# A change to a kernel

A Trainium2 kernel in Tile. Each change is traced through the code before it is run; then its result is given, and at the end why.

## The inputs

From the reference program:

~~~python
D_MODEL = 2048
BATCH = 1
SEQ = 256
DEPTH = 1
MLA_HEADS = 16
MLA_Q_LORA = 512
MLA_KV_LORA = 512
MLA_NOPE_DIM = 128
MLA_ROPE_DIM = 64
MLA_V_DIM = 128
ROPE_THETA = 10000.0
Q_BLOCK = 128
HGRN_HEADS = 16
HGRN_EXPAND = 128
HGRN_HEAD_DIM = D_MODEL // HGRN_HEADS
HGRN_CHUNK = 64
D_FF = 5632
MACARON_SCALE = 0.5
NORM_EPS = 1e-6
MLA_WIDTH = MLA_HEADS * MLA_V_DIM
HGRN_KEY_WIDTH = HGRN_HEADS * HGRN_EXPAND
HGRN_VAL_WIDTH = HGRN_HEADS * HGRN_HEAD_DIM
IN_SPLITS = (MLA_Q_LORA, MLA_KV_LORA, MLA_ROPE_DIM, HGRN_KEY_WIDTH, HGRN_KEY_WIDTH,
             HGRN_VAL_WIDTH, HGRN_VAL_WIDTH, D_MODEL, D_MODEL)
IN_COLS = 13376
kernel_name = "hybrid_mla_hgrn2_macaron_sandwich"
_drawn_inputs = setup_inputs
def setup_inputs(seed: int = 0) -> dict:
    key = jax.random.key(seed)
    ks = jax.random.split(key, 28)
    def w(k, shape, fan_in):
        return jax.random.normal(k, shape, jnp.float32) * (fan_in ** -0.5)
    def gain(k, shape):
        return 1.0 + 0.05 * jax.random.normal(k, shape, jnp.float32)
    x = jax.random.normal(ks[0], (BATCH, SEQ, D_MODEL), jnp.float32)
    offsets = jax.random.randint(ks[1], (BATCH, 1), 0, 4096, dtype=jnp.int32)
    positions = offsets + jnp.arange(SEQ, dtype=jnp.int32)[None, :]
    return {
        "x": x,
        "positions": positions,
        "ffn1_norm_pre": gain(ks[2], (DEPTH, D_MODEL)),
        "ffn1_w_gate": w(ks[3], (DEPTH, D_MODEL, D_FF), D_MODEL),
        "ffn1_w_up": w(ks[4], (DEPTH, D_MODEL, D_FF), D_MODEL),
        "ffn1_w_down": w(ks[5], (DEPTH, D_FF, D_MODEL), D_FF),
        "ffn1_norm_post": gain(ks[6], (DEPTH, D_MODEL)),
        "mix_norm_pre": gain(ks[7], (DEPTH, D_MODEL)),
        "w_in": w(ks[8], (DEPTH, D_MODEL, IN_COLS), D_MODEL),
        "mla_q_norm": gain(ks[9], (DEPTH, MLA_Q_LORA)),
        "mla_w_q_up": w(ks[10], (DEPTH, MLA_Q_LORA, MLA_HEADS * (MLA_NOPE_DIM + MLA_ROPE_DIM)), MLA_Q_LORA),
        "mla_kv_norm": gain(ks[11], (DEPTH, MLA_KV_LORA)),
        "mla_w_kv_up": w(ks[12], (DEPTH, MLA_KV_LORA, MLA_HEADS * (MLA_NOPE_DIM + MLA_V_DIM)), MLA_KV_LORA),
        "mla_w_o": w(ks[13], (DEPTH, MLA_WIDTH, D_MODEL), MLA_WIDTH),
        "hgrn_lb_logits": 0.5 * jax.random.normal(ks[14], (DEPTH + 1, HGRN_KEY_WIDTH), jnp.float32),
        "hgrn_out_norm": gain(ks[15], (DEPTH, HGRN_HEAD_DIM)),
        "hgrn_w_o": w(ks[16], (DEPTH, HGRN_VAL_WIDTH, D_MODEL), HGRN_VAL_WIDTH),
        "w_out": w(ks[17], (DEPTH, D_MODEL, D_MODEL), D_MODEL),
        "mix_norm_post": gain(ks[18], (DEPTH, D_MODEL)),
        "ffn2_norm_pre": gain(ks[19], (DEPTH, D_MODEL)),
        "ffn2_w_gate": w(ks[20], (DEPTH, D_MODEL, D_FF), D_MODEL),
        "ffn2_w_up": w(ks[21], (DEPTH, D_MODEL, D_FF), D_MODEL),
        "ffn2_w_down": w(ks[22], (DEPTH, D_FF, D_MODEL), D_FF),
        "ffn2_norm_post": gain(ks[23], (DEPTH, D_MODEL)),
    }
def setup_inputs(seed=0):
    import zlib
    import numpy as np
    out = dict(_drawn_inputs(seed))
    spreads = {}
    factors = {'mla_q_norm': 5.985,
     'mla_kv_norm': 3.943,
     'ffn2_norm_post': 3.655,
     'hgrn_lb_logits': 6.996,
     'hgrn_out_norm': 8.0}
    for name, (base, spread) in spreads.items():
        noise = np.random.default_rng([zlib.crc32(name.encode()), seed]).standard_normal(out[name].shape)
        drawn = base * np.exp(spread * noise) if base else spread * noise
        out[name] = __import__('jax').numpy.asarray(drawn.astype(out[name].dtype))
    for name, factor in factors.items():
        out[name] = (out[name] * factor).astype(out[name].dtype)
    return out
~~~

## The kernel

This version passes the check below.

~~~python
from contextlib import ExitStack
import numpy as np
import concourse.bass as bass
import concourse.tile as tile
from concourse import mybir
from concourse._compat import with_exitstack
F32 = mybir.dt.float32
F32R = mybir.dt.float32r
BF16 = mybir.dt.bfloat16
I32 = mybir.dt.int32
AF = mybir.ActivationFunctionType
ALU = mybir.AluOpType
AX = mybir.AxisListType
PSUM = bass.MemoryType.PSUM
DRAM = bass.MemoryType.DRAM
P = 128
T = 256
NT = 2
D = 2048
KD = D // P
FF = 5632
KF = FF // P
FF_N = 512
LORA = 512
KL = LORA // P
NH = 16
ROPE = 64
HALF = ROPE // 2
EPS = 1e-6
QK_SCALE = float(192 ** -0.5)
F_MIN = float(2.0 ** -31)
LEVELS = (8, 16, 32, 64)
TWO_PI = 2.0 * np.pi
MAGIC = 1.5 * 2.0 ** 23
def _two_pi_parts():
    parts, rest = [], TWO_PI
    for _ in range(4):
        step = 2.0 ** (np.floor(np.log2(rest)) - 11)
        c = np.floor(rest / step) * step
        parts.append(float(c))
        rest -= c
    parts.append(float(np.float32(rest)))
    return parts
class Ops:
    def __init__(self, ctx, tc, a):
        self.tc, self.nc, self.a = tc, tc.nc, a
        self.const = ctx.enter_context(tc.tile_pool(name="const", bufs=1))
        self.wp = ctx.enter_context(tc.tile_pool(name="wp", bufs=1))
        self.small = ctx.enter_context(tc.tile_pool(name="small", bufs=4))
        self.hp = ctx.enter_context(tc.tile_pool(name="hp", bufs=1))
        self.mm = ctx.enter_context(tc.tile_pool(name="mm", bufs=2, space=PSUM))
        self.tp = ctx.enter_context(tc.tile_pool(name="tp", bufs=2, space=PSUM))
        self.sp = ctx.enter_context(tc.tile_pool(name="sp", bufs=2, space=PSUM))
        self.dram = ctx.enter_context(tc.tile_pool(name="dram", bufs=1, space=DRAM))
        self.slots = KF // 4
        self.early = []
        self.mhalf = self.const.tile([P, 8], F32, name="mhalf")
        self.nc.vector.memset(self.mhalf, -0.5)
        self.ident = self.const.tile([P, P], F32, name="ident")
    def fetch(self, src):
        raw = self.wp.tile([P, 1024], F32, name="raw", bufs=4)
        self.nc.sync.dma_start(out=raw, in_=src)
        return raw
    def load_w(self, src, pool=None):
        nc = self.nc
        raw = self.early.pop(0) if self.early else self.fetch(src)
        if pool is None:
            hi = self.wp.tile([P, 1024], F32R, name="whi", bufs=4)
            lo = self.wp.tile([P, 1024], F32R, name="wlo", bufs=4)
        else:
            both = pool.tile([P, 2, 1024], F32R, name="wpair", tag="s8", bufs=self.slots)
            hi, lo = both[:, 0], both[:, 1]
        nc.scalar.copy(out=hi, in_=raw)
        nc.vector.tensor_tensor(out=lo, in0=raw, in1=hi.bitcast(F32), op=ALU.subtract)
        return hi, lo
    def gemm_t(self, w, act, kt):
        nc = self.nc
        ps = self.mm.tile([P, 2, 512], F32, name="mm")
        for g in range(kt // 4):
            hi, lo = self.load_w(w[g])
            for i in range(4):
                k = g * 4 + i
                for j in range(2):
                    c = slice(i * 256 + j * P, i * 256 + (j + 1) * P)
                    both = act(k)
                    if k == 0:
                        nc.tensor.matmul(ps[:, j], hi[:, c], both, start=True, stop=False)
                        nc.tensor.matmul(ps[:, j, 0:T], lo[:, c], both[:, 0], start=False, stop=False)
                    else:
                        nc.tensor.matmul(ps[:, j, 0:T], lo[:, c], both[:, 0], start=False, stop=False)
                        nc.tensor.matmul(ps[:, j], hi[:, c], both, start=False, stop=k == kt - 1)
        return ps
    def total(self, out, ps):
        self.nc.scalar.copy(out=out, in_=ps[:, :, T:512])
        self.nc.vector.tensor_tensor(out=out, in0=out, in1=ps[:, :, 0:T], op=ALU.add)
    def _tok(self, ps, hi, lo, act, k, kt, i, n, tt):
        nc = self.nc
        r, c, both, o = slice(tt * P, (tt + 1) * P), slice(i * n, (i + 1) * n), act(k), ps[tt][:, 0:n]
        nc.tensor.matmul(o, both[:, 0, r], hi[:, c], start=k == 0, stop=False)
        nc.tensor.matmul(o, both[:, 0, r], lo[:, c], start=False, stop=False)
        nc.tensor.matmul(o, both[:, 1, r], hi[:, c], start=False, stop=k == kt - 1)
    def gemm_n(self, w, act, kt, n=512, late=0, pool=None, own=0, between=None):
        kg = 1024 // n
        banks = self.mm.tile([P, 2, 512], F32, name="mm")
        ps = [banks[:, 0], self.mm.tile([P, 2, 512], F32, name="mm")[:, 1] if late else banks[:, 1]]
        held = []
        for g in range(kt // kg):
            hold = g * kg >= kt - late
            hi, lo = self.load_w(w[g], pool if hold and g * kg >= kt - late + own * kg else None)
            for i in range(kg):
                k = g * kg + i
                self._tok(ps, hi, lo, act, k, kt, i, n, 0)
                if hold:
                    held.append((hi, lo, k, i))
                else:
                    self._tok(ps, hi, lo, act, k, kt, i, n, 1)
        if between is not None:
            between(ps)
        for hi, lo, k, i in held:
            self._tok(ps, hi, lo, act, k, kt, i, n, 1)
        return ps if late else banks
    def split(self, dst_hi, dst_lo, src):
        self.nc.scalar.copy(out=dst_hi, in_=src)
        self.nc.vector.tensor_tensor(out=dst_lo, in0=src, in1=dst_hi.bitcast(F32), op=ALU.subtract)
    def square_sum(self, acc, src):
        junk = self.small.tile([P, 512], BF16, name="junk", bufs=1)
        self.nc.scalar.activation(out=junk[:, 0:src.shape[-1]], in_=src, func=AF.Square, accum_out=acc)
    def rstd_of(self, ssq, n, width, half=False):
        f = 4.0 if half else 1.0
        ms = self.small.tile([P, n], F32, name="ms")
        self.nc.vector.tensor_scalar(out=ms, in0=ssq, scalar1=f / width, scalar2=f * EPS, op0=ALU.mult, op1=ALU.add)
        r = self.small.tile([P, n], F32, name="rs")
        self.nc.gpsimd.tensor_tensor(out=r, in0=ms, in1=self.mhalf[:, 0:n], op=ALU.pow)
        return r
    def row_rstd(self, ssq, half=False):
        s = self.small.tile([P, 1], F32, name="sum4")
        self.nc.vector.tensor_reduce(out=s, in_=ssq, axis=AX.X, op=ALU.add)
        return self.rstd_of(s, 1, D, half)
    def ssq4(self):
        return self.small.tile([P, 4], F32, name="ssq4", bufs=8)
    def bcast(self, name, c):
        w = self.small.tile([P, 512], F32, name="wbc", bufs=4)
        self.nc.sync.dma_start(out=w, in_=self.a[name][:, c * 512:(c + 1) * 512].broadcast_to([P, 512]))
        return w
    def transposed(self, src, act, c, tt):
        pt = self.tp.tile([P, 4, P], F32, name="tp")
        for i in range(4):
            self.nc.tensor.transpose(out=pt[:, i], in_=src[:, i * P:(i + 1) * P], identity=self.ident)
        r = slice(tt * P, (tt + 1) * P)
        self.split(act[:, 0, c * 4:c * 4 + 4, r], act[:, 1, c * 4:c * 4 + 4, r], pt)
    def prenorm(self, x, ssq, wname, act, tt, ws=None):
        rstd = self.row_rstd(ssq)
        for c in range(4):
            w = ws[c] if ws else self.bcast(wname, c)
            xn = self.small.tile([P, 512], F32, name="xn", bufs=2)
            self.nc.vector.scalar_tensor_tensor(out=xn, in0=x[:, c * 512:(c + 1) * 512], scalar=rstd, in1=w,
                                                op0=ALU.mult, op1=ALU.mult)
            self.transposed(xn, act, c, tt)
    def weighted(self, ps, c, z, yssq, wname):
        self.square_sum(yssq[:, c:c + 1], ps)
        w = self.bcast(wname, c)
        self.nc.vector.tensor_tensor(out=z[:, c * 512:(c + 1) * 512], in0=ps, in1=w, op=ALU.mult)
    def residual(self, x, z, yssq, half, done):
        rstd = self.row_rstd(yssq, half)
        for c in range(4):
            cs = slice(c * 512, (c + 1) * 512)
            self.nc.vector.scalar_tensor_tensor(out=x[:, cs], in0=z[:, cs], scalar=rstd, in1=x[:, cs],
                                                op0=ALU.mult, op1=ALU.add)
            done(c, cs)
    def closing(self, w, act, kt, late, own, pool, post, half, x_src, x_dst, nxt):
        z = [pool.tile([P, D], F32, name=f"z{tt}") for tt in range(NT)]
        yssq = [self.ssq4() for _ in range(NT)]
        for c in range(3):
            ps = self.gemm_n(w[c], act, kt)
            for tt in range(NT):
                self.weighted(ps[:, tt], c, z[tt], yssq[tt], post)
        x = [pool.tile([P, D], F32, name="x", tag="s8", bufs=self.slots) for tt in range(NT)]
        for tt in range(NT):
            self.nc.sync.dma_start(out=x[tt], in_=x_src[tt])
        def end(ps, tt):
            self.weighted(ps[tt], 3, z[tt], yssq[tt], post)
            ssq = self.ssq4()
            def done(c, cs):
                if nxt[0]:
                    self.square_sum(ssq[:, c:c + 1], x[tt][:, cs])
                self.nc.sync.dma_start(out=x_dst[tt, :, cs], in_=x[tt][:, cs])
            self.residual(x[tt], z[tt], yssq[tt], half, done)
            if nxt[0]:
                self.prenorm(x[tt], ssq, nxt[0], nxt[1], tt)
        ps = self.gemm_n(w[3], act, kt, late=late, pool=pool, own=own, between=lambda ps: end(ps, 0))
        end(ps, 1)
@with_exitstack
def layer_kernel(ctx, tc, a, out):
    nc = tc.nc
    V, S, G = nc.vector, nc.scalar, nc.gpsimd
    ops = Ops(ctx, tc, a)
    x_mid = [ops.dram.tile([NT, P, D], F32, name=f"x_mid{i}") for i in range(2)]
    def operand(name):
        t = ops.hp.tile([P, 2, KD, T], F32R, name=name, tag="H")
        return t, lambda k: t[:, :, k, :]
    def ffn(n, act, fp, x_src, x_dst, nxt):
        at = [fp.tile([P, 2, 4, T], F32R, name="at", tag="s8", bufs=ops.slots) for _ in range(KF // 4)]
        wg, wu = a[f"ffn{n}_w_gate"], a[f"ffn{n}_w_up"]
        pg = ops.gemm_n(a[f"ffn{n}_w_gate0"], act, KD, late=KD, pool=fp, own=4)
        pu = ops.gemm_n(a[f"ffn{n}_w_up0"], act, KD, late=KD, pool=fp, own=4)
        for tt in range(NT):
            sg = ops.small.tile([P, 512], F32, name="xn", bufs=2)
            S.activation(out=sg, in_=pg[tt], func=AF.Silu)
            V.tensor_tensor(out=sg, in0=sg, in1=pu[tt], op=ALU.mult)
            ops.transposed(sg, at[0], 0, tt)
        for c in range((FF - FF_N) // 256):
            pg = ops.gemm_t(wg[c], act, KD)
            sg = fp.tile([P, 2, T], F32, name="sg", bufs=2)
            ops.total(sg, pg)
            S.activation(out=sg, in_=sg, func=AF.Silu)
            pu = ops.gemm_t(wu[c], act, KD)
            su = ops.small.tile([P, 2, T], F32, name="m", bufs=2)
            ops.total(su, pu)
            V.tensor_tensor(out=sg, in0=sg, in1=su, op=ALU.mult)
            k = FF_N // P + 2 * c
            t, i = at[k // 4], k % 4
            ops.split(t[:, 0, i:i + 2], t[:, 1, i:i + 2], sg)
        new = operand(f"after{n}") if nxt else (None, None)
        ops.closing(a[f"ffn{n}_w_down"], lambda k: at[k // 4][:, :, k % 4, :], KF, 16, 3, fp,
                    f"ffn{n}_norm_post", True, x_src, x_dst, (nxt, new[0]))
        return new
    def fpool(n):
        return tc.tile_pool(name=f"ffn{n}", bufs=1, reuse_waits="tile")
    with fpool(1) as fp:
        h1, act = operand("h1")
        x0 = [fp.tile([P, D], F32, name="x", tag="s8", bufs=ops.slots) for _ in range(NT)]
        ssq = [ops.ssq4() for _ in range(NT)]
        def load_x(tt):
            for c in range(4):
                cs = slice(c * 512, (c + 1) * 512)
                nc.sync.dma_start(out=x0[tt][:, cs], in_=a["x"][tt, :, cs])
        load_x(0)
        nc.sync.dma_start(out=ops.ident, in_=a["ident"])
        ws = [ops.bcast("ffn1_norm_pre", c) for c in range(4)]
        ops.early = [ops.fetch(a["ffn1_w_gate0"][g]) for g in range(2)]
        load_x(1)
        for tt in range(NT):
            for c in range(4):
                ops.square_sum(ssq[tt][:, c:c + 1], x0[tt][:, c * 512:(c + 1) * 512])
            ops.prenorm(x0[tt], ssq[tt], None, h1, tt, ws)
        hm, h = ffn(1, act, fp, a["x"], x_mid[0], "mix_norm_pre")
        c_q = ops.gemm_n(a["w_cq"][0], h, KD, late=KD, pool=fp, own=4)
    mix = ExitStack()
    mx = mix.enter_context(tc.tile_pool(name="mix", bufs=1, reuse_waits="tile"))
    ga = mx.tile([P, KD, T], F32, name="ga")
    def gate_a(c):
        pg = ops.gemm_t(a["w_ga"][c], h, KD)
        g = ga[:, 2 * c:2 * c + 2]
        ops.total(g, pg)
        S.activation(out=g, in_=g, func=AF.Sigmoid)
    def gate_b(c):
        pg = ops.gemm_t(a["w_gb"][c], h, KD)
        t = gbp.tile([P, 2, T], F32, name="gb", bufs=3)
        ops.total(t, pg)
        S.activation(out=t, in_=t, func=AF.Sigmoid)
        return t
    oa = mx.tile([P, 2, NH, T], F32R, name="oa", tag="o")
    with tc.tile_pool(name="mla", bufs=1, reuse_waits="tile") as mp:
        mla(ops, mp, c_q, hm, h, oa, gate_a)
    gate_a(6)
    gate_a(7)
    for c in range(8):
        py = ops.gemm_t(a["mla_w_o"][c], lambda k: oa[:, :, k, :], KD)
        m = ops.small.tile([P, 2, T], F32, name="m", bufs=2)
        ops.total(m, py)
        g = ga[:, 2 * c:2 * c + 2]
        G.tensor_tensor(out=g, in0=g, in1=m, op=ALU.mult)
    ob = mx.tile([P, 2, NH, T], F32R, name="ob", tag="o")
    gbp = mix.enter_context(tc.tile_pool(name="gbp", bufs=3, reuse_waits="tile"))
    with tc.tile_pool(name="hgrn", bufs=1, reuse_waits="tile") as gp:
        hgrn(ops, gp, h, ob)
    with tc.tile_pool(name="mg", bufs=1, side="right", reuse_waits="tile") as mgp:
        mg = mgp.tile([P, 2, KD, T], F32R, name="mg")
        gts = [gate_b(0), gate_b(1)]
        for c in range(8):
            if c < 6:
                gts.append(gate_b(c + 2))
            py = ops.gemm_t(a["hgrn_w_o"][c], lambda k: ob[:, :, k, :], KD)
            m = ops.small.tile([P, 2, T], F32, name="m", bufs=2)
            cs = slice(2 * c, 2 * c + 2)
            ops.total(m, py)
            G.tensor_tensor(out=m, in0=m, in1=gts[c], op=ALU.mult)
            G.tensor_tensor(out=m, in0=m, in1=ga[:, cs], op=ALU.add)
            ops.split(mg[:, 0, cs], mg[:, 1, cs], m)
        mix.close()
        h2, act = operand("h2")
        with tc.tile_pool(name="yp", bufs=1, reuse_waits="tile") as yp:
            ops.slots = 7
            ops.closing(a["w_out"], lambda k: mg[:, :, k, :], KD, 16, 3, yp, "mix_norm_post", False,
                        x_mid[0], x_mid[1], ("ffn2_norm_pre", h2))
    ops.slots = KF // 4
    with fpool(2) as fp:
        ffn(2, act, fp, x_mid[1], out, None)
def rope_tables(ops, pool):
    nc, a = ops.nc, ops.a
    V, S = nc.vector, nc.scalar
    pos_i = pool.tile([P, NT], I32, name="pos_i")
    nc.sync.dma_start(out=pos_i, in_=a["positions"])
    pos = pool.tile([P, NT], F32, name="pos")
    V.tensor_copy(out=pos, in_=pos_i)
    freq = pool.tile([P, HALF], F32, name="freq")
    nc.sync.dma_start(out=freq, in_=a["inv_freq"].broadcast_to([P, HALF]))
    n = NT * HALF
    ang = pool.tile([P, n], F32, name="ang")
    for tt in range(NT):
        V.tensor_scalar(out=ang[:, tt * HALF:(tt + 1) * HALF], in0=freq, scalar1=pos[:, tt:tt + 1],
                        scalar2=None, op0=ALU.mult)
    def nearest(dst, src, step):
        V.tensor_scalar(out=dst, in0=src, scalar1=MAGIC * step, scalar2=MAGIC * step, op0=ALU.add, op1=ALU.subtract)
    turns = pool.tile([P, n], F32, name="turns")
    parts = [pool.tile([P, n], F32, name=f"part{i}") for i in range(3)]
    for use in ((2, 1, 0), (0,)):
        V.tensor_scalar(out=turns, in0=ang, scalar1=1.0 / TWO_PI, scalar2=None, op0=ALU.mult)
        for i in use:
            nearest(parts[i], turns, 2.0 ** (10 * i))
            if i:
                V.tensor_tensor(out=turns, in0=turns, in1=parts[i], op=ALU.subtract)
        for c in _two_pi_parts():
            for i in use:
                V.scalar_tensor_tensor(out=ang, in0=parts[i], scalar=-c, in1=ang, op0=ALU.mult, op1=ALU.add)
    V.tensor_scalar(out=ang, in0=ang, scalar1=3.1415925, scalar2=-3.1415925, op0=ALU.min, op1=ALU.max)
    sin = pool.tile([P, NT, HALF], F32, name="sin")
    cos = pool.tile([P, NT, HALF], F32, name="cos")
    S.activation(out=sin.rearrange("p a b -> p (a b)"), in_=ang, func=AF.Sin)
    S.activation(out=turns, in_=ang, func=AF.Sin, scale=0.5)
    V.tensor_tensor(out=turns, in0=turns, in1=turns, op=ALU.mult)
    V.tensor_scalar(out=cos.rearrange("p a b -> p (a b)"), in0=turns, scalar1=-2.0, scalar2=1.0, op0=ALU.mult,
                    op1=ALU.add)
    return cos, sin
def mla(ops, mp, c_q, hm, h, oa, gate):
    nc, a, small, tp, sp, ident = ops.nc, ops.a, ops.small, ops.tp, ops.sp, ops.ident
    V, S, G = nc.vector, nc.scalar, nc.gpsimd
    def latent(ps, name, norm):
        w = ops.bcast(norm, 0)
        res = mp.tile([P, 2, KL, T], F32R, name=name)
        for tt in range(NT):
            ssq = small.tile([P, 1], F32, name="cssq")
            y = ps[tt] if isinstance(ps, list) else ps[:, tt]
            ops.square_sum(ssq, y)
            rstd = ops.rstd_of(ssq, 1, LORA)
            cn = small.tile([P, LORA], F32, name="xn", bufs=2)
            V.scalar_tensor_tensor(out=cn, in0=y, scalar=rstd, in1=w, op0=ALU.mult, op1=ALU.mult)
            ops.transposed(cn, res, 0, tt)
        return lambda k: res[:, :, k, :]
    def rope(dst, src, tt, n):
        s1, s2 = src[:, :, 0:HALF], src[:, :, HALF:ROPE]
        cb = cos[:, tt].unsqueeze(1).broadcast_to([P, n, HALF])
        sb = sin[:, tt].unsqueeze(1).broadcast_to([P, n, HALF])
        t1 = mp.tile([P, n, HALF], F32, name="rt", bufs=2)
        V.tensor_tensor(out=dst[:, :, 0:HALF], in0=s1, in1=cb, op=ALU.mult)
        V.tensor_tensor(out=t1, in0=s2, in1=sb, op=ALU.mult)
        G.tensor_tensor(out=dst[:, :, 0:HALF], in0=dst[:, :, 0:HALF], in1=t1, op=ALU.subtract)
        t2 = mp.tile([P, n, HALF], F32, name="rt", bufs=2)
        V.tensor_tensor(out=dst[:, :, HALF:ROPE], in0=s1, in1=sb, op=ALU.mult)
        V.tensor_tensor(out=t2, in0=s2, in1=cb, op=ALU.mult)
        G.tensor_tensor(out=dst[:, :, HALF:ROPE], in0=dst[:, :, HALF:ROPE], in1=t2, op=ALU.add)
    cos, sin = rope_tables(ops, mp)
    amask = mp.tile([P, 3, P], F32, name="amask")
    nc.sync.dma_start(out=amask, in_=a["amask"])
    cq = latent(c_q, "cqT", "mla_q_norm")
    ckv = latent(ops.gemm_n(a["w_ckv"][0], h, KD), "ckvT", "mla_kv_norm")
    hi, lo = ops.load_w(a["w_krope"][0])
    ps = ops.mm.tile([P, 2, 512], F32, name="mm")
    for k in range(KD):
        c = slice(k * ROPE, (k + 1) * ROPE)
        o = ps[0:ROPE, 0, 0:T]
        nc.tensor.matmul(o, hi[:, c], hm[:, 0, k, :], start=k == 0, stop=False)
        nc.tensor.matmul(o, hi[:, c], hm[:, 1, k, :], start=False, stop=False)
        nc.tensor.matmul(o, lo[:, c], hm[:, 0, k, :], start=False, stop=k == KD - 1)
    krt = mp.tile([ROPE, T], F32, name="krt")
    V.tensor_copy(out=krt, in_=ps[0:ROPE, 0, 0:T])
    gate(0)
    kr = mp.tile([P, NT, 2, ROPE], F32, name="kr")
    pt = tp.tile([P, 4, P], F32, name="tp")
    for tt in range(NT):
        nc.tensor.transpose(out=pt[:, tt, 0:ROPE], in_=krt[:, tt * P:(tt + 1) * P], identity=ident[0:ROPE, 0:ROPE])
    for tt in range(NT):
        rope(kr[:, tt, 0:1], pt[:, tt, 0:ROPE].unsqueeze(1), tt, 1)
        V.tensor_copy(out=kr[:, tt, 1], in_=kr[:, tt, 0])
    krT = mp.tile([P, T], F32, name="krT")
    pt = tp.tile([P, 4, P], F32, name="tp")
    for tt in range(NT):
        nc.tensor.transpose(out=pt[:, tt], in_=kr[:, tt].rearrange("p a b -> p (a b)"), identity=ident)
    V.tensor_copy(out=krT, in_=pt[:, 0:2].rearrange("p a b -> p (a b)"))
    qrT = mp.tile([P, NH // 2, T], F32, name="qrT")
    def q_rope(c):
        ps = ops.gemm_n(a["w_q_rope"][c], cq, KL)
        for tt in range(NT):
            qr = small.tile([P, 8, ROPE], F32, name="xn", bufs=2)
            rope(qr, ps[:, tt].rearrange("p (a b) -> p a b", b=ROPE), tt, 8)
            pt = tp.tile([P, 4, P], F32, name="tp")
            for i in range(4):
                nc.tensor.transpose(out=pt[:, i], in_=qr[:, 2 * i:2 * i + 2].rearrange("p a b -> p (a b)"),
                                    identity=ident)
            S.copy(out=qrT[:, 4 * c:4 * c + 4, tt * P:(tt + 1) * P], in_=pt)
    def heads_in(pair):
        qn = mp.tile([P, 2, T], F32, name="qn", bufs=3)
        ops.total(qn, ops.gemm_t(a["w_q_nope"][pair], cq, KL))
        kn = mp.tile([P, 2, T], F32, name="kn", bufs=3)
        ops.total(kn, ops.gemm_t(a["w_k_nope"][pair], ckv, KL))
        ps = ops.gemm_n(a["w_v"][pair], ckv, KL, n=256)
        v = mp.tile([P, NT, 256], F32, name="v", bufs=3)
        S.copy(out=v, in_=ps[:, :, 0:256])
        return pair, qn, kn, v
    def attend(pair, qn, kn, v):
        po = tp.tile([P, 2, T], F32, name="tp")
        for j in range(2):
            b = slice(j * ROPE, (j + 1) * ROPE)
            ps = sp.tile([P, 3, P], F32, name="sp")
            for qt in range(2):
                n = (qt + 1) * P
                q = slice(qt * P, (qt + 1) * P)
                o = ps[:, qt:qt + qt + 1].rearrange("p a b -> p (a b)")
                nc.tensor.matmul(o, qn[:, j, q], kn[:, j, 0:n], start=True, stop=False)
                nc.tensor.matmul(o, qrT[b, pair, q], krT[b, 0:n], start=False, stop=True)
            s = mp.tile([P, 3, P], F32, name="s", bufs=3)
            V.scalar_tensor_tensor(out=s, in0=ps, scalar=QK_SCALE, in1=amask, op0=ALU.mult, op1=ALU.add)
            neg = small.tile([P, 2], F32, name="neg")
            V.tensor_reduce(out=neg[:, 0:1], in_=s[:, 0], axis=AX.X, op=ALU.max)
            V.tensor_reduce(out=neg[:, 1:2], in_=s[:, 1:3].rearrange("p a b -> p (a b)"), axis=AX.X, op=ALU.max)
            V.tensor_scalar(out=neg, in0=neg, scalar1=-1.0, scalar2=None, op0=ALU.mult)
            den = small.tile([P, 2], F32, name="den")
            S.activation(out=s[:, 0], in_=s[:, 0], func=AF.Exp, bias=neg[:, 0:1], accum_out=den[:, 0:1])
            S.activation(out=s[:, 1:3], in_=s[:, 1:3], func=AF.Exp, bias=neg[:, 1:2], accum_out=den[:, 1:2])
            inv = small.tile([P, 2], F32, name="inv")
            V.reciprocal(out=inv, in_=den)
            V.tensor_scalar(out=s[:, 0], in0=s[:, 0], scalar1=inv[:, 0:1], scalar2=None, op0=ALU.mult)
            V.tensor_scalar(out=s[:, 1:3], in0=s[:, 1:3], scalar1=inv[:, 1:2], scalar2=None, op0=ALU.mult)
            pt = sp.tile([P, 3, P], F32, name="sp")
            for b3 in range(3):
                nc.tensor.transpose(out=pt[:, b3], in_=s[:, b3], identity=ident)
            pT = mp.tile([P, 3, P], F32, name="pT", bufs=2)
            S.copy(out=pT, in_=pt)
            hd = j * P
            nc.tensor.matmul(po[:, j], v[:, 0, hd:hd + P], pT[:, 0:2].rearrange("p a b -> p (a b)"),
                             start=True, stop=False)
            nc.tensor.matmul(po[:, j, P:T], v[:, 1, hd:hd + P], pT[:, 2], start=False, stop=True)
        ops.split(oa[:, 0, 2 * pair:2 * pair + 2], oa[:, 1, 2 * pair:2 * pair + 2], po)
    q_rope(0)
    nxt = heads_in(0)
    gate(1)
    q_rope(1)
    for pair in range(8):
        cur = nxt
        if pair < 7:
            nxt = heads_in(pair + 1)
        attend(*cur)
        if pair % 2 == 0:
            gate(2 + pair // 2)
def hgrn(ops, gp, h, ob):
    nc, a, small, tp, sp, ident = ops.nc, ops.a, ops.small, ops.tp, ops.sp, ops.ident
    V, S, G = nc.vector, nc.scalar, nc.gpsimd
    nlev = len(LEVELS) + 1
    masks = gp.tile([P, nlev, 2, P], I32, name="masks")
    nc.sync.dma_start(out=masks, in_=a["hmask"])
    onw = gp.tile([P, P], F32, name="onw")
    nc.sync.dma_start(out=onw, in_=a["hgrn_out_norm"].broadcast_to([P, P]))
    lg = gp.tile([P, 2, NH], F32, name="lg")
    nc.sync.dma_start(out=lg, in_=a["hgrn_lb_logits"])
    mxl = gp.tile([P, NH], F32, name="mxl")
    V.tensor_tensor(out=mxl, in0=lg[:, 0], in1=lg[:, 1], op=ALU.max)
    for i in range(2):
        V.tensor_tensor(out=lg[:, i], in0=lg[:, i], in1=mxl, op=ALU.subtract)
    S.activation(out=lg, in_=lg, func=AF.Exp)
    V.tensor_tensor(out=mxl, in0=lg[:, 0], in1=lg[:, 1], op=ALU.add)
    V.reciprocal(out=mxl, in_=mxl)
    lb = gp.tile([P, NH], F32, name="lb")
    V.tensor_tensor(out=lb, in0=lg[:, 0], in1=mxl, op=ALU.mult)
    lb1 = gp.tile([P, NH], F32, name="lb1")
    V.tensor_scalar(out=lb1, in0=lb, scalar1=-1.0, scalar2=1.0, op0=ALU.mult, op1=ALU.add)
    def pair_in(pr):
        tmp = lambda: gp.tile([P, 2, 2, P], F32, name="tmp", bufs=2)
        def total(t, ps):
            o = t.rearrange("p t j n -> p j t n")
            half = lambda s: ps[:, :, s * T:(s + 1) * T].rearrange("p j (t n) -> p j t n", n=P)
            S.copy(out=o, in_=half(1))
            V.tensor_tensor(out=o, in0=o, in1=half(0), op=ALU.add)
        q = gp.tile([P, 2, 2, P], F32, name="q", bufs=2)
        sg = tmp()
        total(q, ops.gemm_t(a["w_hq"][pr], h, KD))
        S.activation(out=sg, in_=q, func=AF.Sigmoid)
        V.tensor_tensor(out=q, in0=q, in1=sg, op=ALU.mult)
        f = gp.tile([P, 2, 2, P], F32, name="f", bufs=2)
        sf = tmp()
        total(sf, ops.gemm_t(a["w_hf"][pr], h, KD))
        S.activation(out=sf, in_=sf, func=AF.Sigmoid)
        for j in range(2):
            c = slice(2 * pr + j, 2 * pr + j + 1)
            G.tensor_scalar(out=f[:, :, j], in0=sf[:, :, j], scalar1=lb1[:, c], scalar2=lb[:, c], op0=ALU.mult,
                            op1=ALU.add)
        k = gp.tile([P, 2, 2, P], F32, name="k", bufs=2)
        G.tensor_scalar(out=k, in0=f, scalar1=-1.0, scalar2=1.0, op0=ALU.mult, op1=ALU.add)
        G.tensor_scalar(out=f, in0=f, scalar1=F_MIN, scalar2=None, op0=ALU.max)
        ps = ops.gemm_n(a["w_hi"][pr], h, KD, n=256)
        v = gp.tile([P, NT, 256], F32, name="hv", bufs=2)
        S.copy(out=v, in_=ps[:, :, 0:256])
        ps = ops.gemm_n(a["w_hg"][pr], h, KD, n=256)
        gt = gp.tile([P, NT, 256], F32, name="hg", bufs=2)
        S.activation(out=gt, in_=ps[:, :, 0:256], func=AF.Sigmoid)
        V.tensor_tensor(out=gt, in0=gt, in1=ps[:, :, 0:256], op=ALU.mult)
        gv = gt.rearrange("p t (c b) -> p (t c) b", b=P)
        G.tensor_tensor(out=gv, in0=gv, in1=onw.unsqueeze(1).broadcast_to([P, 4, P]), op=ALU.mult)
        return pr, q, f, k, v, gt
    def view(t, start, dims):
        return bass.AP(t.tensor, t.offset + start, [list(t.ap[0])] + [list(d) for d in dims])
    def scan(pr, q, f, k, v, gt):
        pre = f
        suf = gp.tile([P, 2, 2, P], F32, name="suf")
        sT = gp.tile([P, 2, 2, P], F32, name="sT", bufs=2)
        cT = gp.tile([P, 2, P], F32, name="cT", bufs=2)
        G.memset(sT, 0.0)
        G.memset(suf, 1.0)
        def part(t, n, early):
            a0, a1 = (0, n) if early else (n, 0)
            return view(t, a0, [[256 + a1 - a0, 2], [2 * n, 128 // n], [1, n]])
        def ends(t, n, early):
            a0, a1 = (n - 1, n) if early else (2 * n - 1, 0)
            return view(t, a0, [[256 + a1 - a0, 2], [2 * n, 128 // n], [0, n]])
        def halves(t, n, tt, early):
            off = n if early == bool(tt) else 0
            return view(t, 256 * tt + off, [[2 * n, 128 // n], [1, n]])
        def placed(t, n, tt, early):
            off = n if early == bool(tt) else 0
            return view(t, off, [[2 * n, 128 // n], [1, n]])
        def double(n):
            V.tensor_tensor(out=part(suf, n, True), in0=part(suf, n, True), in1=ends(pre, n, False), op=ALU.mult)
            V.tensor_tensor(out=part(pre, n, False), in0=part(pre, n, False), in1=ends(pre, n, True), op=ALU.mult)
        def pick(lev, ps):
            m = masks[:, lev].unsqueeze(2).broadcast_to([P, 2, 2, P])
            V.copy_predicated(sT, m, ps)
        double(1)
        double(2)
        A = gp.tile([P, 2, 2, P], F32, name="A8")
        B = gp.tile([P, 2, 2, P], F32, name="B8")
        inv = gp.tile([P, 2, 2, P], F32, name="inv")
        n = 4
        V.reciprocal(out=part(inv, n, True), in_=part(suf, n, True))
        V.reciprocal(out=part(inv, n, False), in_=part(pre, n, False))
        V.tensor_tensor(out=part(A, n, True), in0=part(q, n, True), in1=part(inv, n, True), op=ALU.mult)
        V.tensor_tensor(out=part(A, n, False), in0=part(q, n, False), in1=part(pre, n, False), op=ALU.mult)
        V.tensor_tensor(out=part(B, n, True), in0=part(k, n, True), in1=part(suf, n, True), op=ALU.mult)
        V.tensor_tensor(out=part(B, n, False), in0=part(k, n, False), in1=part(inv, n, False), op=ALU.mult)
        ps = sp.tile([P, 2, 2, P], F32, name="sp")
        for tt in range(NT):
            for j in range(2):
                nc.tensor.matmul(ps[:, tt, j], B[:, tt, j], A[:, tt, j], start=True, stop=True)
        pick(0, ps)
        double(4)
        for i, n in enumerate(LEVELS):
            A = gp.tile([P, 2, P], F32, name="A", bufs=3)
            B = gp.tile([P, 2, P], F32, name="B", bufs=3)
            for tt in range(NT):
                V.tensor_tensor(out=placed(A, n, tt, False), in0=halves(q, n, tt, False), in1=halves(pre, n, tt, False),
                                op=ALU.mult)
                V.tensor_tensor(out=placed(B, n, tt, True), in0=halves(k, n, tt, True), in1=halves(suf, n, tt, True),
                                op=ALU.mult)
            ps = sp.tile([P, 2, 2, P], F32, name="sp")
            for j in range(2):
                nc.tensor.matmul(ps[:, 0, j], B[:, j], A[:, j], start=True, stop=True)
            pick(i + 1, ps[:, 0:1].broadcast_to([P, 2, 2, P]))
            double(n)
        V.tensor_tensor(out=q[:, 1], in0=q[:, 1], in1=pre[:, 1], op=ALU.mult)
        V.tensor_tensor(out=k[:, 0], in0=k[:, 0], in1=suf[:, 0], op=ALU.mult)
        ps = sp.tile([P, 2, 2, P], F32, name="sp")
        for j in range(2):
            nc.tensor.matmul(ps[:, 0, j], k[:, 0, j], q[:, 1, j], start=True, stop=True)
        S.copy(out=cT, in_=ps[:, 0])
        po = tp.tile([P, 4, P], F32, name="tp")
        ssq = small.tile([P, 4], F32, name="ossq")
        for j in range(2):
            hs = slice(j * P, (j + 1) * P)
            nc.tensor.matmul(po[:, 2 * j], sT[:, 0, j], v[:, 0, hs], start=True, stop=True)
            nc.tensor.matmul(po[:, 2 * j + 1], sT[:, 1, j], v[:, 1, hs], start=True, stop=False)
            nc.tensor.matmul(po[:, 2 * j + 1], cT[:, j], v[:, 0, hs], start=False, stop=True)
        for u in range(4):
            ops.square_sum(ssq[:, u:u + 1], po[:, u])
        rstd = ops.rstd_of(ssq, 4, P)
        on = small.tile([P, 4, P], F32, name="xn", bufs=2)
        V.tensor_tensor(out=on, in0=po, in1=rstd.unsqueeze(2).broadcast_to([P, 4, P]), op=ALU.mult)
        for j in range(2):
            V.tensor_tensor(out=on[:, 2 * j:2 * j + 2], in0=on[:, 2 * j:2 * j + 2], in1=gt[:, :, j * P:(j + 1) * P],
                            op=ALU.mult)
        pt = tp.tile([P, 4, P], F32, name="tp")
        for u in range(4):
            nc.tensor.transpose(out=pt[:, u], in_=on[:, u], identity=ident)
        o = pt.rearrange("p (j t) b -> p j (t b)", j=2)
        ops.split(ob[:, 0, 2 * pr:2 * pr + 2], ob[:, 1, 2 * pr:2 * pr + 2], o)
    pend = None
    for pr in range(8):
        new = pair_in(pr)
        if pend is not None:
            scan(*pend)
        pend = new
    scan(*pend)
def _tiles(w, cols, group):
    k, c = w.shape
    return np.ascontiguousarray(
        w.reshape(k // (group * P), group, P, c // cols, cols).transpose(3, 0, 2, 1, 4)
    ).reshape(c // cols, k // (group * P), P, group * cols)
def _tokens(x):
    return np.concatenate([x[:P], x[P:][::-1]])
def _layout(i):
    i = {k: np.asarray(v) for k, v in i.items()}
    f = {}
    f["x"] = _tokens(i["x"].reshape(T, D)).reshape(NT, P, D)
    f["positions"] = _tokens(i["positions"].reshape(T)).reshape(NT, P).T.astype(np.int32, copy=False)
    for n in (1, 2):
        for u in ("gate", "up"):
            w = i[f"ffn{n}_w_{u}"][0]
            f[f"ffn{n}_w_{u}0"] = _tiles(w[:, :FF_N], 512, 2)[0]
            f[f"ffn{n}_w_{u}"] = _tiles(w[:, FF_N:], 256, 4)
        f[f"ffn{n}_w_down"] = _tiles(i[f"ffn{n}_w_down"][0], 512, 2)
        f[f"ffn{n}_norm_pre"] = i[f"ffn{n}_norm_pre"]
        f[f"ffn{n}_norm_post"] = i[f"ffn{n}_norm_post"]
    for name in ("mix_norm_pre", "mix_norm_post", "mla_q_norm", "mla_kv_norm", "hgrn_out_norm"):
        f[name] = i[name]
    w = i["w_in"][0]
    f["w_cq"] = _tiles(w[:, 0:512], 512, 2)
    f["w_ckv"] = _tiles(w[:, 512:1024], 512, 2)
    f["w_krope"] = _tiles(w[:, 1024:1088], ROPE, 16)[0]
    s = 1088
    for name in ("w_hq", "w_hf", "w_hi", "w_hg", "w_ga", "w_gb"):
        f[name] = _tiles(w[:, s:s + D], 256, 4)
        s += D
    qu = i["mla_w_q_up"][0].reshape(LORA, NH, 192)
    f["w_q_nope"] = _tiles(qu[:, :, :128].reshape(LORA, -1), 256, 4)
    f["w_q_rope"] = _tiles(qu[:, :, 128:].reshape(LORA, -1), 512, 2)
    ku = i["mla_w_kv_up"][0].reshape(LORA, NH, 256)
    f["w_k_nope"] = _tiles(ku[:, :, :128].reshape(LORA, -1), 256, 4)
    f["w_v"] = _tiles(ku[:, :, 128:].reshape(LORA, -1), 256, 4)
    f["mla_w_o"] = _tiles(i["mla_w_o"][0], 256, 4)
    f["hgrn_w_o"] = _tiles(i["hgrn_w_o"][0], 256, 4)
    f["w_out"] = _tiles(i["w_out"][0], 512, 2)
    f["hgrn_lb_logits"] = i["hgrn_lb_logits"].reshape(2, NH, P).transpose(2, 0, 1)
    f["ident"] = np.eye(P, dtype=np.float32)
    f["inv_freq"] = (10000.0 ** (-np.arange(HALF) / HALF)).astype(np.float32)[None]
    r, c = np.arange(P)[:, None], np.arange(P)[None]
    seen = lambda m: np.where(m, 0.0, -1e30).astype(np.float32)
    f["amask"] = np.stack([seen(c <= r), seen(c + r >= 0), seen(c >= r)], 1)
    m = [np.stack([(r // 8 == c // 8) & (r <= c), (r // 8 == c // 8) & (r >= c)], 1)]
    for n in LEVELS:
        same = (r // (2 * n) == c // (2 * n)) & (r // n != c // n)
        m.append(np.stack([same & (r < c), same & (r > c)], 1))
    f["hmask"] = np.stack(m, 1).astype(np.int32)
    return f
def kernel(**inputs):
    import concourse.bacc as bacc
    from concourse.bass_utils import run_bass_kernel_spmd
    nc = bacc.Bacc("TRN2", target_bir_lowering=False, num_devices=1)
    arrays, aps = {}, {}
    for name, arr in _layout(inputs).items():
        arr = np.ascontiguousarray(arr)
        arrays["in_" + name] = arr
        aps[name] = nc.dram_tensor("in_" + name, arr.shape, mybir.dt.from_np(arr.dtype), kind="ExternalInput").ap()
    out = nc.dram_tensor("out", (NT, P, D), F32, kind="ExternalOutput").ap()
    with tile.TileContext(nc) as tc:
        layer_kernel(tc, aps, out)
    r = run_bass_kernel_spmd(nc, [arrays], core_ids=[0])
    return _tokens(r.results[0]["out"].reshape(T, D)).reshape(1, T, D)
~~~

## The check

Each version is built for the chip and then run in the instruction-level simulator with its race detector on. The run must end, and the outputs must be finite and agree with the reference within bounds. A version can fail by a data race, a semaphore race, a deadlock, NaN or inf, wrong values, a read of memory that it has not written, or a refusal by the build. The simulator fills memory that was never written with NaN and refuses most reads of bytes that still belong to an earlier tile. Tile gives a tile its slot at its first write; tiles of one tag take their slots in the order in which the code first writes them, while other ready work may be reordered; a deadlock over slots is found when the kernel is built.

## Change 1, to the kernel above

~~~diff
--- before.py
+++ after.py
@@ -30,6 +30,9 @@
 QK_SCALE = float(192 ** -0.5)
 F_MIN = float(2.0 ** -31)
 LEVELS = (8, 16, 32, 64)
+AHEAD = 400
+HOOK = 0.7
+NEXT = -0.3
 TWO_PI = 2.0 * np.pi
 MAGIC = 1.5 * 2.0 ** 23
 def _two_pi_parts():
@@ -99,14 +102,19 @@
         nc.tensor.matmul(o, both[:, 0, r], hi[:, c], start=k == 0, stop=False)
         nc.tensor.matmul(o, both[:, 0, r], lo[:, c], start=False, stop=False)
         nc.tensor.matmul(o, both[:, 1, r], hi[:, c], start=False, stop=k == kt - 1)
-    def gemm_n(self, w, act, kt, n=512, late=0, pool=None, own=0, between=None):
+    def gemm_n(self, w, act, kt, n=512, late=0, pool=None, own=0, hooks=()):
         kg = 1024 // n
         banks = self.mm.tile([P, 2, 512], F32, name="mm")
         ps = [banks[:, 0], self.mm.tile([P, 2, 512], F32, name="mm")[:, 1] if late else banks[:, 1]]
         held = []
+        hooks = list(hooks)
+        def call(at):
+            while hooks and hooks[0][0] <= at:
+                hooks.pop(0)[1](ps)
         for g in range(kt // kg):
             hold = g * kg >= kt - late
             hi, lo = self.load_w(w[g], pool if hold and g * kg >= kt - late + own * kg else None)
+            call(g * kg / kt - 1)
             for i in range(kg):
                 k = g * kg + i
                 self._tok(ps, hi, lo, act, k, kt, i, n, 0)
@@ -114,10 +122,10 @@
                     held.append((hi, lo, k, i))
                 else:
                     self._tok(ps, hi, lo, act, k, kt, i, n, 1)
-        if between is not None:
-            between(ps)
-        for hi, lo, k, i in held:
+        for m, (hi, lo, k, i) in enumerate(held):
+            call(m / len(held))
             self._tok(ps, hi, lo, act, k, kt, i, n, 1)
+        call(1)
         return ps if late else banks
     def split(self, dst_hi, dst_lo, src):
         self.nc.scalar.copy(out=dst_hi, in_=src)
@@ -147,14 +155,19 @@
         for i in range(4):
             self.nc.tensor.transpose(out=pt[:, i], in_=src[:, i * P:(i + 1) * P], identity=self.ident)
         r = slice(tt * P, (tt + 1) * P)
-        self.split(act[:, 0, c * 4:c * 4 + 4, r], act[:, 1, c * 4:c * 4 + 4, r], pt)
+        with self.ahead():
+            self.split(act[:, 0, c * 4:c * 4 + 4, r], act[:, 1, c * 4:c * 4 + 4, r], pt)
+    def ahead(self):
+        return self.tc.high_priority(AHEAD)
     def prenorm(self, x, ssq, wname, act, tt, ws=None):
-        rstd = self.row_rstd(ssq)
+        with self.ahead():
+            rstd = self.row_rstd(ssq)
         for c in range(4):
-            w = ws[c] if ws else self.bcast(wname, c)
-            xn = self.small.tile([P, 512], F32, name="xn", bufs=2)
-            self.nc.vector.scalar_tensor_tensor(out=xn, in0=x[:, c * 512:(c + 1) * 512], scalar=rstd, in1=w,
-                                                op0=ALU.mult, op1=ALU.mult)
+            with self.ahead():
+                w = ws[c] if ws else self.bcast(wname, c)
+                xn = self.small.tile([P, 512], F32, name="xn", bufs=2)
+                self.nc.vector.scalar_tensor_tensor(out=xn, in0=x[:, c * 512:(c + 1) * 512], scalar=rstd, in1=w,
+                                                    op0=ALU.mult, op1=ALU.mult)
             self.transposed(xn, act, c, tt)
     def weighted(self, ps, c, z, yssq, wname):
         self.square_sum(yssq[:, c:c + 1], ps)
@@ -185,10 +198,12 @@
                     self.square_sum(ssq[:, c:c + 1], x[tt][:, cs])
                 self.nc.sync.dma_start(out=x_dst[tt, :, cs], in_=x[tt][:, cs])
             self.residual(x[tt], z[tt], yssq[tt], half, done)
-            if nxt[0]:
-                self.prenorm(x[tt], ssq, nxt[0], nxt[1], tt)
-        ps = self.gemm_n(w[3], act, kt, late=late, pool=pool, own=own, between=lambda ps: end(ps, 0))
+            ends.append(lambda _: self.prenorm(x[tt], ssq, nxt[0], nxt[1], tt) if nxt[0] else None)
+        ends = []
+        ps = self.gemm_n(w[3], act, kt, late=late, pool=pool, own=own,
+                         hooks=[(0, lambda ps: end(ps, 0)), (HOOK, lambda ps: ends[0](ps))])
         end(ps, 1)
+        return [(NEXT, ends[1])]
 @with_exitstack
 def layer_kernel(ctx, tc, a, out):
     nc = tc.nc
@@ -198,10 +213,10 @@
     def operand(name):
         t = ops.hp.tile([P, 2, KD, T], F32R, name=name, tag="H")
         return t, lambda k: t[:, :, k, :]
-    def ffn(n, act, fp, x_src, x_dst, nxt):
+    def ffn(n, act, fp, x_src, x_dst, nxt, hooks=()):
         at = [fp.tile([P, 2, 4, T], F32R, name="at", tag="s8", bufs=ops.slots) for _ in range(KF // 4)]
         wg, wu = a[f"ffn{n}_w_gate"], a[f"ffn{n}_w_up"]
-        pg = ops.gemm_n(a[f"ffn{n}_w_gate0"], act, KD, late=KD, pool=fp, own=4)
+        pg = ops.gemm_n(a[f"ffn{n}_w_gate0"], act, KD, late=KD, pool=fp, own=4, hooks=hooks)
         pu = ops.gemm_n(a[f"ffn{n}_w_up0"], act, KD, late=KD, pool=fp, own=4)
         for tt in range(NT):
             sg = ops.small.tile([P, 512], F32, name="xn", bufs=2)
@@ -221,9 +236,9 @@
             t, i = at[k // 4], k % 4
             ops.split(t[:, 0, i:i + 2], t[:, 1, i:i + 2], sg)
         new = operand(f"after{n}") if nxt else (None, None)
-        ops.closing(a[f"ffn{n}_w_down"], lambda k: at[k // 4][:, :, k % 4, :], KF, 16, 3, fp,
+        hooks = ops.closing(a[f"ffn{n}_w_down"], lambda k: at[k // 4][:, :, k % 4, :], KF, 16, 3, fp,
                     f"ffn{n}_norm_post", True, x_src, x_dst, (nxt, new[0]))
-        return new
+        return *new, hooks
     def fpool(n):
         return tc.tile_pool(name=f"ffn{n}", bufs=1, reuse_waits="tile")
     with fpool(1) as fp:
@@ -243,8 +258,8 @@
             for c in range(4):
                 ops.square_sum(ssq[tt][:, c:c + 1], x0[tt][:, c * 512:(c + 1) * 512])
             ops.prenorm(x0[tt], ssq[tt], None, h1, tt, ws)
-        hm, h = ffn(1, act, fp, a["x"], x_mid[0], "mix_norm_pre")
-        c_q = ops.gemm_n(a["w_cq"][0], h, KD, late=KD, pool=fp, own=4)
+        hm, h, hooks = ffn(1, act, fp, a["x"], x_mid[0], "mix_norm_pre")
+        c_q = ops.gemm_n(a["w_cq"][0], h, KD, late=KD, pool=fp, own=4, hooks=hooks)
     mix = ExitStack()
     mx = mix.enter_context(tc.tile_pool(name="mix", bufs=1, reuse_waits="tile"))
     ga = mx.tile([P, KD, T], F32, name="ga")
@@ -291,11 +306,11 @@
         h2, act = operand("h2")
         with tc.tile_pool(name="yp", bufs=1, reuse_waits="tile") as yp:
             ops.slots = 7
-            ops.closing(a["w_out"], lambda k: mg[:, :, k, :], KD, 16, 3, yp, "mix_norm_post", False,
+            hooks = ops.closing(a["w_out"], lambda k: mg[:, :, k, :], KD, 16, 3, yp, "mix_norm_post", False,
                         x_mid[0], x_mid[1], ("ffn2_norm_pre", h2))
     ops.slots = KF // 4
     with fpool(2) as fp:
-        ffn(2, act, fp, x_mid[1], out, None)
+        ffn(2, act, fp, x_mid[1], out, None, hooks)
 def rope_tables(ops, pool):
     nc, a = ops.nc, ops.a
     V, S = nc.vector, nc.scalar
@@ -382,11 +397,14 @@
     for tt in range(NT):
         rope(kr[:, tt, 0:1], pt[:, tt, 0:ROPE].unsqueeze(1), tt, 1)
         V.tensor_copy(out=kr[:, tt, 1], in_=kr[:, tt, 0])
-    krT = mp.tile([P, T], F32, name="krT")
+    krT = mp.tile([P, 2, T], F32, name="krT")
+    G.memset(krT, 0.0)
     pt = tp.tile([P, 4, P], F32, name="tp")
     for tt in range(NT):
         nc.tensor.transpose(out=pt[:, tt], in_=kr[:, tt].rearrange("p a b -> p (a b)"), identity=ident)
-    V.tensor_copy(out=krT, in_=pt[:, 0:2].rearrange("p a b -> p (a b)"))
+    for j in range(2):
+        b = slice(j * ROPE, (j + 1) * ROPE)
+        V.tensor_copy(out=krT[b, j], in_=pt[b, 0:2].rearrange("p a b -> p (a b)"))
     qrT = mp.tile([P, NH // 2, T], F32, name="qrT")
     def q_rope(c):
         ps = ops.gemm_n(a["w_q_rope"][c], cq, KL)
@@ -410,14 +428,13 @@
     def attend(pair, qn, kn, v):
         po = tp.tile([P, 2, T], F32, name="tp")
         for j in range(2):
-            b = slice(j * ROPE, (j + 1) * ROPE)
             ps = sp.tile([P, 3, P], F32, name="sp")
             for qt in range(2):
                 n = (qt + 1) * P
                 q = slice(qt * P, (qt + 1) * P)
                 o = ps[:, qt:qt + qt + 1].rearrange("p a b -> p (a b)")
                 nc.tensor.matmul(o, qn[:, j, q], kn[:, j, 0:n], start=True, stop=False)
-                nc.tensor.matmul(o, qrT[b, pair, q], krT[b, 0:n], start=False, stop=True)
+                nc.tensor.matmul(o, qrT[:, pair, q], krT[:, j, 0:n], start=False, stop=True)
             s = mp.tile([P, 3, P], F32, name="s", bufs=3)
             V.scalar_tensor_tensor(out=s, in0=ps, scalar=QK_SCALE, in1=amask, op0=ALU.mult, op1=ALU.add)
             neg = small.tile([P, 2], F32, name="neg")
@@ -455,7 +472,7 @@
 def hgrn(ops, gp, h, ob):
     nc, a, small, tp, sp, ident = ops.nc, ops.a, ops.small, ops.tp, ops.sp, ops.ident
     V, S, G = nc.vector, nc.scalar, nc.gpsimd
-    nlev = len(LEVELS) + 1
+    nlev = 1 + sum(n < 32 for n in LEVELS)
     masks = gp.tile([P, nlev, 2, P], I32, name="masks")
     nc.sync.dma_start(out=masks, in_=a["hmask"])
     onw = gp.tile([P, P], F32, name="onw")
@@ -528,7 +545,7 @@
             off = n if early == bool(tt) else 0
             return view(t, off, [[2 * n, 128 // n], [1, n]])
         def double(n):
-            V.tensor_tensor(out=part(suf, n, True), in0=part(suf, n, True), in1=ends(pre, n, False), op=ALU.mult)
+            G.tensor_tensor(out=part(suf, n, True), in0=part(suf, n, True), in1=ends(pre, n, False), op=ALU.mult)
             V.tensor_tensor(out=part(pre, n, False), in0=part(pre, n, False), in1=ends(pre, n, True), op=ALU.mult)
         def pick(lev, ps):
             m = masks[:, lev].unsqueeze(2).broadcast_to([P, 2, 2, P])
@@ -562,7 +579,13 @@
             ps = sp.tile([P, 2, 2, P], F32, name="sp")
             for j in range(2):
                 nc.tensor.matmul(ps[:, 0, j], B[:, j], A[:, j], start=True, stop=True)
-            pick(i + 1, ps[:, 0:1].broadcast_to([P, 2, 2, P]))
+            if n < 32:
+                pick(i + 1, ps[:, 0:1].broadcast_to([P, 2, 2, P]))
+            else:
+                for b0 in range(0, P, 2 * n):
+                    first, second = slice(b0, b0 + n), slice(b0 + n, b0 + 2 * n)
+                    S.copy(out=sT[first, 0, :, second], in_=ps[first, 0, :, second])
+                    S.copy(out=sT[second, 1, :, first], in_=ps[second, 0, :, first])
             double(n)
         V.tensor_tensor(out=q[:, 1], in0=q[:, 1], in1=pre[:, 1], op=ALU.mult)
         V.tensor_tensor(out=k[:, 0], in0=k[:, 0], in1=suf[:, 0], op=ALU.mult)
@@ -643,7 +666,7 @@
     seen = lambda m: np.where(m, 0.0, -1e30).astype(np.float32)
     f["amask"] = np.stack([seen(c <= r), seen(c + r >= 0), seen(c >= r)], 1)
     m = [np.stack([(r // 8 == c // 8) & (r <= c), (r // 8 == c // 8) & (r >= c)], 1)]
-    for n in LEVELS:
+    for n in (n for n in LEVELS if n < 32):
         same = (r // (2 * n) == c // (2 * n)) & (r // n != c // n)
         m.append(np.stack([same & (r < c), same & (r > c)], 1))
     f["hmask"] = np.stack(m, 1).astype(np.int32)
~~~

### Trace

1. The diff, in its order.
- Constants `AHEAD`, `HOOK = 0.7`, `NEXT = -0.3`.
- `gemm_n` replaces `between` by a list of hooks, called after each `load_w` and before each held product.
- `transposed` and `prenorm` raise the priority of their split, rstd, weight load and `xn` work (tags `wbc`, `xn`, `tp`).
- `closing` puts `prenorm` into a list `ends`, runs the first at 0.7 and returns the second.
- `ffn` passes hooks on; `c_q` and ffn2's gate receive one.
- `krT` grows to `[P, 2, T]`, is zeroed, and `attend` contracts over 128 partitions.
- `masks` has fewer levels; `double` puts `suf` on GpSimd; levels 32 and 64 use ScalarE copies into `sT`; the host mask matches.

2. Hook timing in `closing`. With kt = 44 and kg = 2, `call(g * kg / kt - 1)` runs from -1 at g=0 through -0.5 at g=11 to -0.045 at g=21. Keys 0 and 0.7 do not fire there. There are 16 held entries. At m=0, `call(0)` runs `end(ps, 0)`, the old place of `between`. At m=11 the value is 0.6875; at m=12 it is 0.75, so `ends[0]` runs. `ends` is bound before `gemm_n`, and `end(ps, 0)` has appended by then. The lambda captures that call's own `tt` and `ssq`. The indices are right.

3. The hook carried into the next product. There kt = 16, kg = 2: values are -1, -0.875, ..., -0.375 at g=5, -0.25 at g=6. So `ends[1]` fires after the load of g=6. Does anything read tokens 128:256 of the operand earlier? `late=KD` makes `hold` true for every g, so the loop issues only `_tok(..., 0)`, which reads `both[:, 0, r]` with r = 0:128. The tt=1 products run from `held`, after the write. Row block 0 was written by `ends[0]` in the previous `closing`. Both halves are written before their first read.

4. PSUM. `mm` has 2 slots of 2 banks, `tp` 2, `sp` 2: eight banks. The carried product takes two `mm` tiles; the second's first write is a held tt=1 product and waits for `end(ps, 1)`, which depends on no later work. The hook's transposes use `tp`. No cycle of slots forms here.

5. Tags. `ssq4` has 8 buffers; four are made per `closing`, and the deferred one is followed by no further `ssq4` before its read. `wbc` and `xn` are written and consumed in code order inside the hook. Could raised priority invert them? First writes within a tag keep code order, and the consumers are in the same raised block or directly after it. In ffn1, `x` takes two `s8` slots and the pool pairs five, the seven released by `at[0..6]`. During `c_q`, `x[1]` stays live until g=6, while other slots (`at[7..10]`, the five pairs, `x[0]`) free without it. Four pairs can proceed.

6. The second `closing` is inside `with tc.tile_pool(name="yp")`, and its returned hook runs in `ffn(2, ...)`, after `yp` closes and `ffn2` opens. Does `x[1]` survive? The layouts: `yp` has z0, z1 (16 KiB), then `s8` of 7 slots; `x[1]`, in its second slot, would lie 24 to 32 KiB from the base. `ffn2` starts `s8` at the same base. Its pool pairs come at g=4, 5, 6, 7; if slots go in order these are 0-8, 8-16, 16-24, 24-32 KiB. The hook runs after the load of g=6, so the pair over `x[1]` is written at g=7, later in code than the read.

7. That slot order is an inference, so the step needs the release as well. Tile makes one release per tile, depending on all its accessors, and `reuse_waits="tile"` has a new tile wait on the old tiles. If the late reads count as accessors, any pair placed on `x[1]` waits for them, and they depend on `x[1]`, `ssq` and the `rstd` made from it, `wbc`, `xn` and `tp`, none of which needs that pair. The scheduler may then place the transposes first. Whether the builder accepts an access after the pool's exit is not in the printed lines. This stays the open risk, without a shown failure.

8. `krT`. `G.memset(krT, 0.0)` writes all, then VectorE copies partitions 0:64 into j=0 and 64:128 into j=1 from `pt`, whose rows hold `kr` twice. Tile orders the two engines' overlapping writes. The product with `qrT[:, pair, q]` sums 128 rows; for j=0 rows 64:128 multiply zeros, for j=1 rows 0:64 do. `qrT` is fully written by `q_rope(0)` and `q_rope(1)`, with finite values. The sum equals the old one.

9. Space in the mla phase is near the limit. The mla pool: rope tables 1984, amask 1536, latents 16384, rt 2048, krt and kr 2048, krT 2048, qrT 8192, qn, kn, v 18432, s 4608, pT 3072: 60352 bytes. With ga and oa (49152) this is 109504. The ffn pool over the same outer pools takes 11 × 8192 + 4096 + 16384 = 110592 and already fits. The new total is lower by 1088 bytes.

10. `double`. GpSimd reads `ends(pre, n, False)`, the last elements of the late runs, while VectorE then writes `part(pre, n, False)`, the same bytes. That write after read is across engines, and Tile tracks it. All operands are SBUF float32, so GpSimd may take them. Each Q7 core stays on its own 16 partitions.

11. Levels 32 and 64. For n=32, b0 = 0 and 64: copies use partitions 0:32, 32:64, 64:96, 96:128. For n=64: 0:64 and 64:128. The old mask for tt=0 is `same & (r < c)`: r in the first half, c in the second, which is `sT[first, 0, :, second]`. For tt=1 it is `r > c`, which is `sT[second, 1, :, first]`. Both j are kept by the middle `:`. The matmuls write all of `ps[:, 0]`; A and B are complete because tt=0 and tt=1 fill opposite halves. ScalarE may read PSUM and write SBUF.

12. Masks: `nlev` = 1 + 2 = 3 and the host stacks one base plus n = 8, 16, also 3. `pick` uses levels 0, 1, 2 only. Shapes agree.

13. ffn2 passes `nxt` None: the lambdas return None, and `return *new, hooks` gives three values, unpacked for ffn1 and ignored for ffn2. No name is missing.

14. Weighing: arithmetic, slots, space and cross-engine orders close. The riskiest new access is the read of `x[1]` of `yp` inside `ffn2`; the per-tile release that depends on all accessors, with `reuse_waits="tile"`, is what closes it, and a refusal or a stale read there would be the first failure if it did not. The forecast is a pass, with that reservation.

Verdict before the run: it passes the check (chance of passing: 64 in 100).

### Result

The version passed the check.

## Why change 1 passed

A near version read memory that it had not written, or went out of bounds:

~~~text
RuntimeError: Attempt to read data for sbuf tensor after1_4283 (id: 612) accessed memory that's potentially conflicting with
  - h1_86 (line 211, id: 8)
~~~

From that version to this one:

~~~diff
--- before.py
+++ after.py
@@ -33,4 +33,5 @@
 AHEAD = 400
 HOOK = 0.7
+NEXT = -0.3
 TWO_PI = 2.0 * np.pi
 MAGIC = 1.5 * 2.0 ** 23
@@ -107,7 +108,12 @@
         ps = [banks[:, 0], self.mm.tile([P, 2, 512], F32, name="mm")[:, 1] if late else banks[:, 1]]
         held = []
+        hooks = list(hooks)
+        def call(at):
+            while hooks and hooks[0][0] <= at:
+                hooks.pop(0)[1](ps)
         for g in range(kt // kg):
             hold = g * kg >= kt - late
             hi, lo = self.load_w(w[g], pool if hold and g * kg >= kt - late + own * kg else None)
+            call(g * kg / kt - 1)
             for i in range(kg):
                 k = g * kg + i
@@ -117,11 +123,8 @@
                 else:
                     self._tok(ps, hi, lo, act, k, kt, i, n, 1)
-        hooks = list(hooks)
         for m, (hi, lo, k, i) in enumerate(held):
-            while hooks and m >= hooks[0][0] * len(held):
-                hooks.pop(0)[1](ps)
+            call(m / len(held))
             self._tok(ps, hi, lo, act, k, kt, i, n, 1)
-        for _, hook in hooks:
-            hook(ps)
+        call(1)
         return ps if late else banks
     def split(self, dst_hi, dst_lo, src):
@@ -201,5 +204,5 @@
                          hooks=[(0, lambda ps: end(ps, 0)), (HOOK, lambda ps: ends[0](ps))])
         end(ps, 1)
-        return [(0.2, ends[1])]
+        return [(NEXT, ends[1])]
 @with_exitstack
 def layer_kernel(ctx, tc, a, out):
~~~

The delicate place is the second half of the next product's operand. `ends[1]`, now run inside the next `gemm_n`, is what writes tokens 128:256. With kt = 16 and kg = 2, `call(g * kg / kt - 1)` gives -0.375 at g = 5 and -0.25 at g = 6, so `NEXT = -0.3` fires at g = 6. Because `late=KD` holds every group, that loop issues only `_tok(..., 0)`, on tokens 0:128. Every tt = 1 product comes from `held`, after the write.

The near version returned `(0.2, ends[1])` and tested `m >= hooks[0][0] * len(held)`, that is m >= 3.2. The hook ran at m = 4, after the held products m = 0 to 3 had read tokens 128:256 of `after1`. `h1` and `after1` share tag "H" in a pool with `bufs=1`, so those bytes still belonged to `h1`. This is the pair the message names. The deciding rule comes from the message and the stated check: most reads of bytes that still belong to an earlier tile are refused, and this one was. Tile orders a read only behind writes traced before it.

The same hook reads `x[1]` of `yp` after that pool closes. The run shows this is accepted; which slot it occupies is not printed.

The trace in hindsight. Step 3 decided it: g = 5 against g = 6, and `late=KD` making every tt = 1 product held. The recounts of steps 2, 4 and 9 hold: 16 held entries, eight banks, and 109504 against 110592 bytes. Step 6 guesses the slot order ("if slots go in order"), and step 7 rests on unprinted builder behaviour for accesses after a pool's exit. The pass settles that the build accepts those accesses and that the simulator finds no stale read or race there. It does not settle the actual layout, and a chip run is not run.

To carry over. When the writer of part of an operand is deferred into the loop that consumes it, compute the exact iteration at which it fires and check that every read of that part is issued later in the code.
